# A change to a kernel

A Trainium2 kernel in Tile for eight cores. Each change is traced through the code before it is run; then its result is given, and at the end why.

## The inputs

From the reference program:

~~~python
D_MODEL = 2048
BATCH = 1
SEQ = 256
DEPTH = 1
A_HEADS = 8
A_HEAD_DIM = 128
A_WIDTH = A_HEADS * A_HEAD_DIM
MOBA_BLOCK = 256
MOBA_TOPK = 3
MOBA_Q_CHUNK = 16
REL_BUCKETS = 32
REL_MAX_EXACT = 16
REL_MAX_DIST = 128
B_HEADS = 8
B_KEY_DIM = 128
B_VAL_DIM = 128
B_FWIDTH = B_HEADS * B_KEY_DIM
B_IWIDTH = B_HEADS * B_VAL_DIM
HGRN_CHUNK = 64
D_FF = ((8 * D_MODEL // 3 + 255) // 256) * 256
PLE_DIM = 256
NORM_EPS = 1e-6
IN_SIZES = (A_WIDTH, A_WIDTH, A_WIDTH, B_FWIDTH, B_FWIDTH, B_IWIDTH, B_IWIDTH, D_MODEL, D_MODEL)
IN_WIDTH = sum(IN_SIZES)
kernel_name = "hybrid_moba_hgrn2_gated_block"
_first_inputs = setup_float32
_narrow_inputs = setup_float32
~~~

The reference program's inputs, by name, type and shape, before any split over the cores:

~~~text
x: bfloat16 [1, 256, 2048]
p: bfloat16 [1, 1, 256, 256]
norm_mix: bfloat16 [1, 2048]
w_in: bfloat16 [1, 2048, 11264]
hgrn_norm: bfloat16 [1, 1024]
w_proj_a: bfloat16 [1, 1024, 2048]
w_proj_b: bfloat16 [1, 1024, 2048]
w_out: bfloat16 [1, 2048, 2048]
norm_ffn: bfloat16 [1, 2048]
w_gate_up: bfloat16 [1, 2048, 11264]
w_down: bfloat16 [1, 5632, 2048]
w_ple: bfloat16 [1, 256, 2048]
w_ple_gate: bfloat16 [1, 2048, 2048]
rel_bias: bfloat16 [32, 8]
hgrn_lb_logits: bfloat16 [2, 1024]
norm_final: bfloat16 [2048]
~~~

## The kernel

This version passes the check below. Lines that stand in the diff are not repeated here, as marked.

~~~python
# ... lines 1 to 4 stand in the diff
ALL = ("core_a", "core_b", "hbm")
F32, BF = mybir.dt.float32, mybir.dt.bfloat16
AF, OP = mybir.ActivationFunctionType, mybir.AluOpType
NEG = -1.0e30
EPS = 1e-6
D, S, KT = 2048, 256, 16
FF, FS = 5632, 704
GROUPS = [list(range(8))]
def input_shard_spec():
    return {
        "norm_ffn": (None, ALL),
        "hgrn_norm": (None, ALL),
        "hgrn_lb_logits": (None, ALL),
        "rel_bias": (None, ALL),
        "norm_final": (ALL,),
        "w_proj_a": (None, None, ALL),
        "w_proj_b": (None, None, ALL),
        "w_out": (None, None, ALL),
        "w_down": (None, None, ALL),
        "w_ple": (None, None, ALL),
        "w_ple_gate": (None, None, ALL),
    }
def _bucket_onehot():
    table = np.zeros((33, 384), np.float32)
    for j in range(384):
        n = 255 - j
        if n < 0:
            table[32, j] = 1.0
            continue
        if n < 16:
            b = n
        else:
            b = 16 + int(np.float32(np.log(np.float32(n) / np.float32(16))) / np.float32(math.log(8.0)) * np.float32(16))
            b = min(b, 31)
        table[b, j] = 1.0
    return table
def kernel(tc, ins, outs):
    nc = tc.nc
# ... lines 43 to 64 stand in the diff
            return ps.tile([128, 512], F32, name=name, tag="acc", bufs=4)
# ... lines 66 to 140 stand in the diff
                s = next(sem_i)
                inc = cc.remote_dma_broadcast_einops(dst, src, remote_sem=s, repeat="R p f -> S p R f")
                cc.wait_inc(s, inc, acquire=[dst])
            ones_f = cst.tile([128, 256], F32, name="ones_f")
# ... lines 145 to 151 stand in the diff
            pcol = aux("pcol", [128, 21], BF)
# ... lines 153 to 262 stand in the diff
            V.tensor_scalar(kk[:], f[:], -1.0, 1.0, op0=OP.mult, op1=OP.add)
            B = t1("B")
            V.tensor_tensor_scan(B[:], ones_f[:], lf[:], 0.0, OP.mult, OP.add)
            bst = wk.tile([128, 4, 1], F32, name="bst")
            V.memset(bst[:, 0, :], 0.0)
            V.tensor_copy(bst[:, 1:4, 0], B[:, 63:192:64])
            bl = t1("bl")[:].rearrange("p (n c) -> p n c", n=4)
            V.tensor_tensor(bl, B[:].rearrange("p (n c) -> p n c", n=4), bst[:].to_broadcast([128, 4, 64]), op=OP.subtract)
            eb = t1("eb")
            A.activation(eb[:], bl.rearrange("p n c -> p (n c)"), AF.Exp)
            kd = []
            for n in range(4):
                w = 64 * (n + 1)
                ke = t1(f"ke{n}")[:, 0:w]
                A.activation(ke, B[:, 0:w], AF.Exp, scale=-1.0, bias=bst[:, n, :])
                kn = wk.tile([128, 128 * (n // 2 + 1)], BF, name=f"kn{n}")
                if w % 128:
# ... lines 280 to 293 stand in the diff
                T.matmul(pa0[:, 64 * n:64 * n + 64], kd[n][:, 0:128], qd[:, 64 * n:64 * n + 64], start=True, stop=True)
            for n in (2, 3):
                T.matmul(pa1[:, 64 * (n - 2):64 * (n - 1)], kd[n][:, 128:256], qd[:, 64 * n:64 * n + 64], start=True, stop=True)
            a0 = wk.tile([128, 256], BF, name="a0")
            a1 = wk.tile([128, 128], BF, name="a1")
# ... lines 299 to 448 stand in the diff
~~~

## The check

Each version is built for the chip and then run in the instruction-level simulator with its race detector on. The run must end, and the outputs must be finite and agree with the reference within bounds. A version can fail by a data race, a semaphore race, a deadlock, NaN or inf, wrong values, a read of memory that it has not written, or a refusal by the build. The simulator fills memory that was never written with NaN and refuses most reads of bytes that still belong to an earlier tile. Tile gives a tile its slot at its first write; tiles of one tag take their slots in the order in which the code first writes them, while other ready work may be reordered; a deadlock over slots is found when the kernel is built.

## Change 1, to the kernel above

~~~diff
--- before.py
+++ after.py
@@ -1,4 +1,5 @@
 import math
+from contextlib import ExitStack
 import ml_dtypes
 import numpy as np
 from concourse import bass, mybir
@@ -43,22 +44,23 @@
     out = outs[0]
     V, A, P, T, G = nc.vector, nc.scalar, nc.gpsimd, nc.tensor, nc.sync
     pid = G.partition_id()
+    ET = mybir.EngineType
     c_ident = nc.inline_tensor(np.eye(128).astype(ml_dtypes.bfloat16), name="c_ident")
     c_mask = nc.inline_tensor(np.triu(np.ones((128, 128))).astype(ml_dtypes.bfloat16), name="c_mask")
     c_oh = nc.inline_tensor(_bucket_onehot().astype(ml_dtypes.bfloat16), name="c_oh")
     skew = nc.dram_tensor("skew", [128 * 384], BF)
-    from contextlib import ExitStack
     with ExitStack() as es:
         cst = es.enter_context(tc.sbuf_pool(name="cst", bufs=1))
         wp = es.enter_context(tc.sbuf_pool(name="wp", bufs=1))
         ex = es.enter_context(tc.sbuf_pool(name="ex", bufs=1))
         wk = es.enter_context(tc.sbuf_pool(name="wk", bufs=1))
         ps = es.enter_context(tc.psum_pool(name="ps", bufs=1))
-        ya_all = ex.tile([128, 8, 256], BF, name="ya_all")
+        ya_all = [ex.tile([128, 8, 128], BF, name=f"ya_all{h}") for h in range(2)]
         yb_all = ex.tile([128, 8, 256], BF, name="yb_all")
-        mx_all = ex.tile([128, 8, 512], BF, name="mx_all")
-        h2_all = ex.tile([128, 8, 516], BF, name="h2_all")
-        act_all = [ex.tile([128, 8, 256], BF, name=f"act_all{i}") for i in range(5)]
+        mx_all = [ex.tile([128, 8, 256], BF, name=f"mx_all{h}") for h in range(2)]
+        h2_all = [ex.tile([128, 8, 258], BF, name=f"h2_all{h}") for h in range(2)]
+        a01_all = [ex.tile([128, 8, 256], BF, name=f"a01_all{h}") for h in range(2)]
+        act_all = {i: ex.tile([128, 8, 256], BF, name=f"act_all{i}") for i in (2, 3, 4)}
         rem_all = ex.tile([64, 8, 256], BF, name="rem_all")
         x2_all, fin_all = mx_all, h2_all
         def acc(name):
@@ -66,75 +68,92 @@
         def aux(name, shape, dt=F32):
             return ps.tile(shape, dt, name=name, tag="aux", bufs=4)
         def t1(name):
-            return wk.tile([128, 256], F32, name=name, tag="t1", bufs=10)
+            return wk.tile([128, 256], F32, name=name, tag="t1", bufs=12)
+        def w8(name):
+            return wp.tile([128, 16, 256], BF, name=name, tag="w8", bufs=6)
+        es.enter_context(tc.manual_schedule(engines={ET.PE, ET.Activation, ET.SP, ET.Pool}))
+        A.preload_act_table_set("silu_and_others")
         ident = cst.tile([128, 128], BF, name="ident")
-        G.dma_start(out=ident[:], in_=c_ident[:, :])
+        A.dma_start(out=ident[:], in_=c_ident[:, :])
+        x_sb = wp.tile([128, 2, 2048], BF, name="x_sb", tag="w8", bufs=6)
+        for h in range(2):
+            for t in range(2):
+                G.dma_start(out=x_sb[:, t, 1024 * h:1024 * h + 1024], in_=ins["x"][0, 128 * t:128 * t + 128, 1024 * h:1024 * h + 1024])
         st = cst.tile([21, 128], BF, name="st")
         A.dma_start(out=st[0:16, :], in_=ins["norm_mix"][0, :].rearrange("(k p) -> k p", p=128))
         A.dma_start(out=st[16:18, :], in_=ins["norm_ffn"][0, :].rearrange("(k p) -> k p", p=128))
         A.dma_start(out=st[18:19, :], in_=ins["hgrn_norm"][:, :])
         A.dma_start(out=st[19:21, :], in_=ins["hgrn_lb_logits"][:, :])
-        x_sb = wp.tile([128, 2, 2048], BF, name="x_sb", tag="w8", bufs=6)
-        for h in range(2):
-            for t in range(2):
-                G.dma_start(out=x_sb[:, t, 1024 * h:1024 * h + 1024], in_=ins["x"][0, 128 * t:128 * t + 128, 1024 * h:1024 * h + 1024])
-        w_in = ins["w_in"]
-        def w8(name):
-            return wp.tile([128, 16, 256], BF, name=name, tag="w8", bufs=6)
-        blocks = {}
-        tiles8 = [w8(f"wq{i}") for i in range(4)]
-        order = ["qa", "ka", "va", "fb", "qb", "ib", "gb"]
-        base = {"qa": 0, "ka": 1024, "va": 2048, "qb": 3072, "fb": 4096, "ib": 5120, "gb": 6144}
-        for i, n in enumerate(order):
-            v = tiles8[i // 2][:, :, 128 * (i % 2):128 * (i % 2) + 128]
-            G.dma_start(out=v, in_=w_in[0, :, bass.ds(pid * 128 + base[n], 128)].rearrange("(k p) c -> p k c", p=128))
-            blocks[n] = v
         oh = cst.tile([33, 384], BF, name="oh")
         A.dma_start(out=oh[:], in_=c_oh[:, :])
         rb = cst.tile([32, 1], BF, name="rb")
         A.dma_start(out=rb[:], in_=ins["rel_bias"][:, :])
         mask = cst.tile([128, 128], BF, name="mask")
         A.dma_start(out=mask[:], in_=c_mask[:, :])
-        gate_w = []
-        for i, off in enumerate((7168, 9216)):
-            g = w8(f"wgate{i}")
-            G.dma_start(out=g[:], in_=w_in[0, :, bass.ds(pid * 256 + off, 256)].rearrange("(k p) c -> p k c", p=128))
-            gate_w.append(g)
+        loads = []
+        def load(dst, src):
+            i = G.dma_start(out=dst, in_=src)
+            if len(loads) >= 3:
+                tc.add_manual_dep(i.ins if hasattr(i, "ins") else i, loads[-3].name,
+                                  mybir.DependencyInfo(mybir.DependencyClass.Sync, mybir.DependencyReason.DATA))
+            loads.append(i.ins if hasattr(i, "ins") else i)
+        def load_k(dst, src, parts=2):
+            n = dst.shape[1] // parts
+            for j in range(parts):
+                load(dst[:, n * j:n * j + n, :], src[128 * n * j:128 * n * (j + 1), :].rearrange("(k p) c -> p k c", p=128))
+        w_in = ins["w_in"]
+        base = {"qa": 0, "ka": 1024, "va": 2048, "qb": 3072, "fb": 4096, "ib": 5120, "gb": 6144}
+        blocks, gate_w = {}, {}
+        tiles8 = {}
+        for n, tname, half in (("fb", "fg", 0), ("ga", None, 0), ("gb", "fg", 1), ("qb", "qi", 0), ("ib", "qi", 1),
+                               ("ka", "kq", 0), ("qa", "kq", 1), ("gbt", None, 0), ("va", "va", 0)):
+            if tname is None:
+                off = 7168 if n == "ga" else 9216
+                g = w8(f"w_{n}")
+                load_k(g[:], w_in[0, :, bass.ds(pid * 256 + off, 256)])
+                gate_w[0 if n == "ga" else 1] = g
+                continue
+            if tname not in tiles8:
+                tiles8[tname] = w8(f"w_{tname}")
+            v = tiles8[tname][:, :, 128 * half:128 * half + 128]
+            load_k(v, w_in[0, :, bass.ds(pid * 128 + base[n], 128)])
+            blocks[n] = v
         wpab = w8("wpab")
-        G.dma_start(out=wpab[:, 0:8, :], in_=ins["w_proj_a"][0].rearrange("(k p) c -> p k c", p=128))
-        G.dma_start(out=wpab[:, 8:16, :], in_=ins["w_proj_b"][0].rearrange("(k p) c -> p k c", p=128))
+        load(wpab[:, 8:16, :], ins["w_proj_b"][0].rearrange("(k p) c -> p k c", p=128))
+        load(wpab[:, 0:8, :], ins["w_proj_a"][0].rearrange("(k p) c -> p k c", p=128))
         xres = wk.tile([128, 2, 256], BF, name="xres")
-        G.dma_start(out=xres[:], in_=ins["x"][0, :, bass.ds(pid * 256, 256)].rearrange("(t p) c -> p t c", p=128))
-        p_sb = wk.tile([128, 2, 256], BF, name="p_sb")
-        G.dma_start(out=p_sb[:], in_=ins["p"][0, 0].rearrange("(t p) c -> p t c", p=128))
+        load(xres[:], ins["x"][0, :, bass.ds(pid * 256, 256)].rearrange("(t p) c -> p t c", p=128))
         wo = w8("wo")
-        G.dma_start(out=wo[:], in_=ins["w_out"][0].rearrange("(k p) c -> p k c", p=128))
+        load_k(wo[:], ins["w_out"][0])
         wgu = {}
         for c0, cw in ((0, 320), (320, 384)):
-            for which, off in (("g", 0), ("u", FF)):
-                t = wp.tile([128, 16, cw], BF, name=f"wgu_{which}{c0}")
-                G.dma_start(out=t[:], in_=ins["w_gate_up"][0, :, bass.ds(pid * FS + off + c0, cw)].rearrange("(k p) c -> p k c", p=128))
-                wgu[which, c0] = t
+            t = wp.tile([128, 2, 16, cw], BF, name=f"wgu{c0}")
+            for j in range(2):
+                for which, off in ((0, 0), (1, FF)):
+                    load(t[:, which, 8 * j:8 * j + 8, :], ins["w_gate_up"][0, 1024 * j:1024 * j + 1024, bass.ds(pid * FS + off + c0, cw)].rearrange("(k p) c -> p k c", p=128))
+            wgu[c0] = t
+        p_sb = wk.tile([128, 2, 256], BF, name="p_sb")
+        load(p_sb[:], ins["p"][0, 0].rearrange("(t p) c -> p t c", p=128))
         wple = wp.tile([128, 2, 256], BF, name="wple")
-        G.dma_start(out=wple[:], in_=ins["w_ple"][0].rearrange("(k p) c -> p k c", p=128))
+        load(wple[:], ins["w_ple"][0].rearrange("(k p) c -> p k c", p=128))
         gfin = cst.tile([128, 256], BF, name="gfin")
-        G.dma_start(out=gfin[:], in_=ins["norm_final"][:].unsqueeze(0).to_broadcast([128, 256]))
+        load(gfin[:], ins["norm_final"][:].unsqueeze(0).to_broadcast([128, 256]))
         starts = [0, 128, 320, 448, 576]
         wd_full = []
         wdv = ins["w_down"][0].rearrange("(r f) c -> f r c", f=FS)
         wd_tiles = [w8(f"wd{i}") for i in range(3)]
         for i, s0 in enumerate(starts):
             v = wd_tiles[i // 2][:, 8 * (i % 2):8 * (i % 2) + 8, :]
-            G.dma_start(out=v, in_=wdv[s0:s0 + 128])
+            load(v, wdv[s0:s0 + 128])
             wd_full.append(v)
         wd_rem = wd_tiles[2][:, 8:12, :]
         for par in range(2):
-            G.dma_start(out=wd_rem[64 * par:64 * par + 64], in_=wdv[256:320, par::2, :])
+            load(wd_rem[64 * par:64 * par + 64], wdv[256:320, par::2, :])
         wg = w8("wg")
-        G.dma_start(out=wg[:], in_=ins["w_ple_gate"][0].rearrange("(k p) c -> p k c", p=128))
+        load_k(wg[:], ins["w_ple_gate"][0])
         with tc.collective(
-            replica_groups=GROUPS, sems=12,
-            shared_outs=[t[:] for t in (ya_all, yb_all, mx_all, h2_all, *act_all, rem_all)],
+            replica_groups=GROUPS, sems=17,
+            shared_outs=[t[:] for t in (*ya_all, yb_all, *mx_all, *h2_all, *a01_all, *act_all.values(), rem_all)],
         ) as cc:
             sem_i = iter(cc.sems)
             def gather(dst, src):
@@ -145,7 +164,7 @@
             V.memset(ones_f[:], 1.0)
             ones_b = cst.tile([128, 128], BF, name="ones_b")
             V.memset(ones_b[:], 1.0)
-            neghalf = cst.tile([128, 256], F32, name="neghalf")
+            neghalf = cst.tile([128, 2], F32, name="neghalf")
             V.memset(neghalf[:], -0.5)
             epsc = cst.tile([128, 1], F32, name="epsc")
             V.memset(epsc[:], EPS)
@@ -153,110 +172,82 @@
             T.transpose(pcol[:], st[:], ident[0:21, 0:21])
             cols = cst.tile([128, 21], F32, name="cols")
             V.tensor_copy(cols[:], pcol[:])
+            def pow_rstd(s, name, n):
+                V.tensor_scalar(s, s, 1.0 / D, EPS, op0=OP.mult, op1=OP.add)
+                r = wk.tile([128, n], F32, name=name)
+                P.tensor_tensor(r[:], s, neghalf[:, 0:n], op=OP.pow)
+                return r
+            ssx = wk.tile([128, 4], F32, name="ssx")
+            for h in range(2):
+                for t in range(2):
+                    A.activation(act_all[2][:].rearrange("p r t -> p (r t)")[:, 0:1024], x_sb[:, t, 1024 * h:1024 * h + 1024], AF.Square, accum_out=ssx[:, 2 * h + t:2 * h + t + 1])
+            xT = []
+            for k in range(KT):
+                pt = aux(f"ptx{k}", [128, 256], BF)
+                for t in range(2):
+                    T.transpose(pt[:, 128 * t:128 * t + 128], x_sb[:, t, 128 * k:128 * k + 128], ident[:])
+                xk = wk.tile([128, 256], BF, name=f"xT{k}")
+                V.tensor_scalar(xk[:], pt[:], cols[:, k:k + 1], None, op0=OP.mult)
+                xT.append(xk)
+            sx = wk.tile([128, 2], F32, name="sx")
+            V.tensor_tensor(sx[:], ssx[:, 0:2], ssx[:, 2:4], op=OP.add)
+            rs = pow_rstd(sx[:], "rs", 2)
             rbx = cst.tile([33, 128], BF, name="rbx")
             V.memset(rbx[:], NEG)
             V.tensor_copy(rbx[0:32, :], rb[:].to_broadcast([32, 128]))
             pu = aux("pu", [128, 384])
             T.matmul(pu[:], rbx[:], oh[:], start=True, stop=True)
             u_sb = wk.tile([128, 384], BF, name="u_sb")
-            V.tensor_copy(u_sb[:], pu[:])
+            A.copy(u_sb[:], pu[:])
             A.dma_start(out=skew[:].rearrange("(p w) -> p w", p=128), in_=u_sb[:])
             tmat = wk.tile([128, 256], BF, name="tmat")
             A.dma_start(out=tmat[:], in_=bass.AP(skew[:].tensor, 127, [[383, 128], [1, 256]]))
-            ssx = wk.tile([128, 2], F32, name="ssx")
-            A.activation(act_all[0][:].rearrange("p r t -> p (r t)"), x_sb[:, 0, :], AF.Square, accum_out=ssx[:, 0:1])
-            V.scalar_tensor_tensor(act_all[1][:].rearrange("p r t -> p (r t)"), x_sb[:, 1, :], 1.0, x_sb[:, 1, :], op0=OP.mult, op1=OP.mult, accum_out=ssx[:, 1:2])
-            rs = wk.tile([128, 2], F32, name="rs")
-            A.activation(rs[:], ssx[:], AF.Ln, scale=1.0 / D, bias=epsc[:])
-            A.activation(rs[:], rs[:], AF.Exp, scale=-0.5)
-            xT = []
-            for k in range(KT):
-                pt = aux(f"ptx{k}", [128, 256], BF)
-                for t in range(2):
-                    T.transpose(pt[:, 128 * t:128 * t + 128], x_sb[:, t, 128 * k:128 * k + 128], ident[:])
-                xk = wk.tile([128, 256], BF, name=f"xT{k}")
-                if k % 2:
-                    A.activation(xk[:], pt[:], AF.Copy, scale=cols[:, k:k + 1])
-                else:
-                    V.tensor_scalar(xk[:], pt[:], cols[:, k:k + 1], None, op0=OP.mult)
-                xT.append(xk)
-            def bcast_cols(name, col2):
-                dg = wk.tile([128, 256], F32, name=name + "_dg", tag="dg", bufs=1)
-                for t in range(2):
-                    V.tensor_scalar(dg[:, 128 * t:128 * t + 128], ident[:], col2[:, t:t + 1], None, op0=OP.mult)
-                pb = aux(name + "_ps", [128, 256])
-                T.matmul(pb[:], ones_f[:, 0:128], dg[:], start=True, stop=True)
-                r = wk.tile([128, 256], F32, name=name)
-                V.tensor_copy(r[:], pb[:])
-                return r
-            rbc = bcast_cols("rbc", rs)
             def proj_t(w, name):
                 a = acc(name)
                 for k in range(KT):
                     T.matmul(a[:, 0:256], w[:, k, :], xT[k][:], start=(k == 0), stop=(k == KT - 1))
                 return a
-            def proj_v(w, name):
-                r = []
-                for t in range(2):
-                    a = acc(f"{name}{t}")
-                    for k in range(KT):
-                        T.matmul(a[:, 0:128], xT[k][:, 128 * t:128 * t + 128], w[:, k, :], start=(k == 0), stop=(k == KT - 1))
-                    o = wk.tile([128, 128], BF, name=f"{name}_sb{t}")
-                    A.activation(o[:], a[:, 0:128], AF.Copy, scale=rs[:, t:t + 1])
-                    r.append(o)
-                return r
+            def proj_v(w, name, t):
+                a = acc(f"{name}{t}")
+                for k in range(KT):
+                    T.matmul(a[:, 0:128], xT[k][:, 128 * t:128 * t + 128], w[:, k, :], start=(k == 0), stop=(k == KT - 1))
+                o = wk.tile([128, 128], BF, name=f"{name}_sb{t}")
+                A.activation(o[:], a[:, 0:128], AF.Copy, scale=rs[:, t:t + 1])
+                return o
             def evac_r(a, name, dt):
                 o = t1(name) if dt == F32 else wk.tile([128, 256], dt, name=name)
                 V.tensor_tensor(o[:], a[:, 0:256], rbc[:], op=OP.mult)
                 return o
-            qT = evac_r(proj_t(blocks["qa"], "p_qa"), "qT", BF)
-            kT = evac_r(proj_t(blocks["ka"], "p_ka"), "kT", BF)
-            va = proj_v(blocks["va"], "va")
-            pT = {}
-            yaT = wk.tile([128, 256], BF, name="yaT")
+            dgx = t1("dgx")
             for t in range(2):
-                n = 128 * (t + 1)
-                pl = aux(f"pl{t}", [128, n])
-                T.matmul(pl[:], qT[:, 128 * t:128 * t + 128], kT[:, 0:n], start=True, stop=True)
-                lg = t1(f"lg{t}")[:, 0:n]
-                V.scalar_tensor_tensor(lg, pl[:], 1.0 / math.sqrt(128.0), tmat[:, 256 - n:256], op0=OP.mult, op1=OP.add)
-                nm = wk.tile([128, 1], F32, name=f"nm{t}")
-                V.tensor_reduce(nm[:], lg, mybir.AxisListType.X, OP.max, negate=True)
-                pe = wk.tile([128, n], BF, name=f"pe{t}")
-                sm = wk.tile([128, 1], F32, name=f"sm{t}")
-                A.activation(pe[:], lg, AF.Exp, bias=nm[:], accum_out=sm[:])
-                ri = wk.tile([128, 1], F32, name=f"ri{t}")
-                V.reciprocal(ri[:], sm[:])
-                dg = wk.tile([128, 128], BF, name=f"dga{t}")
-                V.tensor_scalar(dg[:], ident[:], ri[:], None, op0=OP.mult)
-                for k in range(t + 1):
-                    pp = aux(f"pp{t}{k}", [128, 128])
-                    T.matmul(pp[:], pe[:, 128 * k:128 * k + 128], dg[:], start=True, stop=True)
-                    o = wk.tile([128, 128], BF, name=f"pT{t}{k}")
-                    V.tensor_copy(o[:], pp[:])
-                    pT[t, k] = o
-                py = aux(f"py{t}", [128, 128])
-                for k in range(t + 1):
-                    T.matmul(py[:], va[k][:], pT[t, k][:], start=(k == 0), stop=(k == t))
-                V.tensor_copy(yaT[:, 128 * t:128 * t + 128], py[:])
-            gather(ya_all[:], yaT[:])
+                V.tensor_scalar(dgx[:, 128 * t:128 * t + 128], ident[:], rs[:, t:t + 1], None, op0=OP.mult)
+            p_fb = proj_t(blocks["fb"], "p_fb")
+            pb = aux("rbc_ps", [128, 256])
+            T.matmul(pb[:], ones_f[:, 0:128], dgx[:], start=True, stop=True)
+            rbc = wk.tile([128, 256], F32, name="rbc")
+            V.tensor_copy(rbc[:], pb[:])
             lbe = wk.tile([128, 4], F32, name="lbe")
-            V.tensor_tensor(lbe[:, 0:1], cols[:, 20:21], cols[:, 19:20], op=OP.subtract)
-            A.activation(lbe[:, 1:2], lbe[:, 0:1], AF.Exp)
-            V.tensor_scalar(lbe[:, 1:2], lbe[:, 1:2], 1.0, None, op0=OP.add)
-            V.reciprocal(lbe[:, 2:3], lbe[:, 1:2])
-            V.tensor_scalar(lbe[:, 3:4], lbe[:, 2:3], -1.0, 1.0, op0=OP.mult, op1=OP.add)
-            def sig_exp(src, name):
-                e = t1(name + "_e")
-                A.activation(e[:], src[:], AF.Exp, scale=-1.0)
-                V.tensor_scalar(e[:], e[:], 1.0, None, op0=OP.add)
-                s = t1(name)
-                V.reciprocal(s[:], e[:])
-                return s
-            fpre = evac_r(proj_t(blocks["fb"], "p_fb"), "fpre", F32)
-            fsg = sig_exp(fpre, "fsg")
+            V.tensor_tensor(lbe[:, 0:1], cols[:, 19:20], cols[:, 20:21], op=OP.subtract)
+            A.activation(lbe[:, 1:2], lbe[:, 0:1], AF.Tanh, scale=0.5)
+            V.tensor_scalar(lbe[:, 2:3], lbe[:, 1:2], 0.25, 0.75, op0=OP.mult, op1=OP.add)
+            V.tensor_scalar(lbe[:, 3:4], lbe[:, 1:2], -0.25, 0.25, op0=OP.mult, op1=OP.add)
+            fpre = evac_r(p_fb, "fpre", F32)
+            fth = t1("fth")
+            A.activation(fth[:], fpre[:], AF.Tanh, scale=0.5)
+            graw = {}
+            def gate(i):
+                for m in range(2):
+                    a = proj_t(gate_w[i][:, :, 128 * m:128 * m + 128], f"p_g{i}{m}")
+                    graw[i, m] = wk.tile([128, 256], F32, name=f"graw{i}{m}")
+                    V.tensor_tensor(graw[i, m][:], a[:, 0:256], rbc[:], op=OP.mult)
+            gate(0)
+            gpre = evac_r(proj_t(blocks["gb"], "p_gb"), "gpre", F32)
+            gsl = wk.tile([128, 256], F32, name="gsl")
+            A.activation(gsl[:], gpre[:], AF.Silu)
+            V.tensor_scalar(gsl[:], gsl[:], cols[:, 18:19], None, op0=OP.mult)
+            A.preload_act_table_set("natural_log_exp_and_others")
             f = t1("f")
-            V.tensor_scalar(f[:], fsg[:], lbe[:, 3:4], lbe[:, 2:3], op0=OP.mult, op1=OP.add)
+            V.tensor_scalar(f[:], fth[:], lbe[:, 3:4], lbe[:, 2:3], op0=OP.mult, op1=OP.add)
             lf = t1("lf")
             A.activation(lf[:], f[:], AF.Ln)
             kk = t1("kk")
@@ -280,14 +271,11 @@
                     V.memset(kn[:, w:w + 64], 0.0)
                 V.tensor_tensor(kn[:, 0:w], kk[:, 0:w], ke, op=OP.mult)
                 kd.append(kn)
-            qpre = evac_r(proj_t(blocks["qb"], "p_qb"), "qpre", F32)
+            p_qb = proj_t(blocks["qb"], "p_qb")
+            qpre = evac_r(p_qb, "qpre", F32)
             qd = wk.tile([128, 256], BF, name="qd")
             V.tensor_tensor(qd[:], qpre[:], eb[:], op=OP.mult)
-            vb = proj_v(blocks["ib"], "vb")
-            gpre = evac_r(proj_t(blocks["gb"], "p_gb"), "gpre", F32)
-            gsg = sig_exp(gpre, "gsg")
-            gsl = t1("gsl")
-            V.tensor_tensor(gsl[:], gpre[:], gsg[:], op=OP.mult)
+            vb = [proj_v(blocks["ib"], "vb", t) for t in range(2)]
             pa0 = aux("pa0", [128, 256])
             pa1 = aux("pa1", [128, 128])
             for n in range(4):
@@ -299,150 +287,240 @@
             V.tensor_tensor(a0[:, 0:128], pa0[:, 0:128], mask[:], op=OP.mult)
             A.copy(a0[:, 128:256], pa0[:, 128:256])
             V.tensor_tensor(a1[:], pa1[:], mask[:], op=OP.mult)
+            kT = evac_r(proj_t(blocks["ka"], "p_ka"), "kT", BF)
             po = aux("po", [128, 256])
             T.matmul(po[:, 0:128], vb[0][:], a0[:, 0:128], start=True, stop=True)
             T.matmul(po[:, 128:256], vb[0][:], a0[:, 128:256], start=True, stop=False)
             T.matmul(po[:, 128:256], vb[1][:], a1[:], start=False, stop=True)
             osq = wk.tile([128, 256], BF, name="osq")
             A.activation(osq[:], po[:], AF.Square)
+            og = t1("og")
+            V.tensor_tensor(og[:], po[:], gsl[:], op=OP.mult)
+            qT = evac_r(proj_t(blocks["qa"], "p_qa"), "qT", BF)
             pos = aux("pos", [128, 256])
             T.matmul(pos[:], ones_b[:], osq[:], start=True, stop=True)
             oln = t1("oln")
             A.activation(oln[:], pos[:], AF.Ln, scale=1.0 / 128, bias=epsc[:])
             orr = t1("orr")
             A.activation(orr[:], oln[:], AF.Exp, scale=-0.5)
-            og = t1("og")
-            V.scalar_tensor_tensor(og[:], po[:], cols[:, 18:19], gsl[:], op0=OP.mult, op1=OP.mult)
             ybT = wk.tile([128, 256], BF, name="ybT")
             V.tensor_tensor(ybT[:], og[:], orr[:], op=OP.mult)
             gather(yb_all[:], ybT[:])
+            pes, dgs = [], []
+            for t in range(2):
+                n = 128 * (t + 1)
+                pl = aux(f"pl{t}", [128, n])
+                T.matmul(pl[:], qT[:, 128 * t:128 * t + 128], kT[:, 0:n], start=True, stop=True)
+                lg = t1(f"lg{t}")[:, 0:n]
+                V.scalar_tensor_tensor(lg, pl[:], 1.0 / math.sqrt(128.0), tmat[:, 256 - n:256], op0=OP.mult, op1=OP.add)
+                nm = wk.tile([128, 1], F32, name=f"nm{t}")
+                V.tensor_reduce(nm[:], lg, mybir.AxisListType.X, OP.max, negate=True)
+                pe = wk.tile([128, n], BF, name=f"pe{t}")
+                sm = wk.tile([128, 1], F32, name=f"sm{t}")
+                A.activation(pe[:], lg, AF.Exp, bias=nm[:], accum_out=sm[:])
+                ri = wk.tile([128, 1], F32, name=f"ri{t}")
+                V.reciprocal(ri[:], sm[:])
+                dg = wk.tile([128, 128], BF, name=f"dga{t}")
+                V.tensor_scalar(dg[:], ident[:], ri[:], None, op0=OP.mult)
+                pes.append(pe)
+                dgs.append(dg)
+            A.preload_act_table_set("silu_and_others")
+            gate(1)
             gts = {}
+            for i in range(2):
+                gts[i] = wk.tile([128, 2, 256], F32, name=f"gt{i}")
+                for m in range(2):
+                    A.activation(gts[i][:, m, :], graw[i, m][:], AF.Tanh, scale=0.5)
+            pT = {}
+            for t in range(2):
+                for k in range(t + 1):
+                    pp = aux(f"pp{t}{k}", [128, 128])
+                    T.matmul(pp[:], pes[t][:, 128 * k:128 * k + 128], dgs[t][:], start=True, stop=True)
+                    o = wk.tile([128, 128], BF, name=f"pT{t}{k}")
+                    V.tensor_copy(o[:], pp[:])
+                    pT[t, k] = o
+            va = []
+            for t in range(2):
+                va.append(proj_v(blocks["va"], "va", t))
+                py = aux(f"py{t}", [128, 128])
+                for k in range(t + 1):
+                    T.matmul(py[:], va[k][:], pT[t, k][:], start=(k == 0), stop=(k == t))
+                yaT = wk.tile([128, 128], BF, name=f"yaT{t}")
+                V.tensor_copy(yaT[:], py[:])
+                gather(ya_all[t][:], yaT[:])
+            def half(t, h):
+                return t[:, :, 128 * h:128 * h + 128]
+            def v3(t):
+                return t.rearrange("p (m t) -> p m t", m=2)
+            def proj_y(i, h):
+                a = acc(f"p_m{i}{h}")
+                for m in range(2):
+                    for r in range(8):
+                        T.matmul(a[:, 128 * m:128 * m + 128], wpab[:, 8 * i + r, 128 * m:128 * m + 128],
+                                 ya_all[h][:, r, :] if i == 0 else yb_all[:, r, 128 * h:128 * h + 128], start=(r == 0), stop=(r == 7))
+                o = t1(f"mxp{i}{h}")
+                V.scalar_tensor_tensor(v3(o[:]), half(gts[i], h), 1.0, v3(a[:, 0:256]), op0=OP.add, op1=OP.mult)
+                return o
+            mb = [proj_y(1, h) for h in range(2)]
+            xrT = wk.tile([128, 2, 256], BF, name="xrT")
+            pt = aux("p_xr", [128, 512], BF)
             for m in range(2):
+                for t in range(2):
+                    T.transpose(pt[:, 256 * m + 128 * t:256 * m + 128 * t + 128], xres[:, t, 128 * m:128 * m + 128], ident[:])
+            A.copy(xrT[:].rearrange("p m t -> p (m t)"), pt[:])
+            for h in range(2):
+                ma = proj_y(0, h)
+                mx = wk.tile([128, 256], BF, name=f"mx{h}")
+                V.tensor_tensor(mx[:], ma[:], mb[h][:], op=OP.add)
+                gather(mx_all[h][:], mx[:])
+            x1T = wk.tile([128, 2, 256], F32, name="x1T")
+            rs2 = []
+            for h in range(2):
+                hs = slice(128 * h, 128 * h + 128)
+                h2 = wk.tile([128, 258], BF, name=f"h2{h}")
+                x1s = wk.tile([128, 2, 128], BF, name=f"x1s{h}")
+                pss = aux(f"pss{h}", [128, 1])
+                for m in range(2):
+                    a = acc(f"p_x1{m}{h}")
+                    for k in range(KT):
+                        T.matmul(a[:, 0:128], wo[:, k, 128 * m:128 * m + 128], mx_all[h][:, k // 2, 128 * (k % 2):128 * (k % 2) + 128], start=(k == 0), stop=(k == KT - 1))
+                    V.scalar_tensor_tensor(x1T[:, m, hs], a[:, 0:128], 0.5, xrT[:, m, hs], op0=OP.mult, op1=OP.add)
+                    A.activation(x1s[:, m, :], x1T[:, m, hs], AF.Square)
+                    V.tensor_scalar(h2[:, 128 * m:128 * m + 128], x1T[:, m, hs], cols[:, 16 + m:17 + m], None, op0=OP.mult)
+                for m in range(2):
+                    T.matmul(pss[:], x1s[:, m, :], ones_b[:, 0:1], start=(m == 0), stop=(m == 1))
+                V.tensor_copy(h2[:, 256:257], pss[:])
+                V.tensor_tensor(h2[:, 257:258], pss[:], h2[:, 256:257], op=OP.subtract)
+                gather(h2_all[h][:], h2[:])
+            def rstd_of(parts, name):
+                s = wk.tile([128, 1], F32, name=name)
+                V.tensor_reduce(s[:], parts, mybir.AxisListType.XY, OP.add)
+                return pow_rstd(s[:], name + "_r", 1)
+            r2 = wk.tile([128, 256], F32, name="r2")
+            def gu_mm(a, lhs, h, n=128):
+                for k in range(KT):
+                    if h is None:
+                        for q in range(2):
+                            T.matmul(a[0:n, 128 * q:128 * q + 128], lhs(k), h2_all[q][:, k // 2, 128 * (k % 2):128 * (k % 2) + 128], start=(k == 0), stop=(k == KT - 1))
+                    else:
+                        T.matmul(a[0:n, 128 * h:128 * h + 128], lhs(k), h2_all[h][:, k // 2, 128 * (k % 2):128 * (k % 2) + 128], start=(k == 0), stop=(k == KT - 1))
+            def wcol(which, i):
+                w = wgu[0 if i < 2 else 320]
+                c = starts[i] - (0 if i < 2 else 320)
+                return lambda k: w[:, which, k, c:c + 128]
+            def act_of(g, u, r, o, n, name, w):
+                gr = t1(name + "_g")[0:n, 0:w]
+                V.tensor_tensor(gr, g, r[0:n], op=OP.mult)
+                sl = t1(name + "_s")[0:n, 0:w]
+                A.activation(sl, gr, AF.Silu)
+                ur = t1(name + "_u")[0:n, 0:w]
+                V.tensor_tensor(ur, u[0], u[1], op=OP.mult)
+                V.tensor_tensor(o, sl, ur, op=OP.mult)
+            a01 = [wk.tile([128, 256], BF, name=f"a01{h}") for h in range(2)]
+            ar = wk.tile([64, 256], BF, name="act_r")
+            arts = []
+            for h in range(2):
+                hs = slice(128 * h, 128 * h + 128)
+                gu_t = []
                 for i in range(2):
-                    a = proj_t(gate_w[i][:, :, 128 * m:128 * m + 128], f"p_g{i}{m}")
-                    raw = evac_r(a, f"graw{i}{m}", F32)
-                    g = wk.tile([128, 256], F32, name=f"gt{i}{m}")
-                    A.activation(g[:], raw[:], AF.Tanh, scale=0.5)
-                    gts[i, m] = g
-            xrT = wk.tile([128, 2, 256], BF, name="xrT")
+                    g, u = acc(f"p_gg{i}{h}"), acc(f"p_uu{i}{h}")
+                    gu_mm(g, wcol(0, i), h)
+                    gu_mm(u, wcol(1, i), h)
+                    if i == 0:
+                        rs2 = rstd_of(h2_all[h][:, :, 256:258], f"rs2{h}")
+                        dg2 = wk.tile([128, 128], F32, name=f"dg2{h}")
+                        V.tensor_scalar(dg2[:], ident[:], rs2[:], None, op0=OP.mult)
+                        pr2 = aux(f"pr2{h}", [128, 128])
+                        T.matmul(pr2[:], ones_f[:, 0:128], dg2[:], start=True, stop=True)
+                        V.tensor_copy(r2[:, hs], pr2[:])
+                    act_of(g[:, hs], (u[:, hs], r2[:, hs]), r2[:, hs], a01[h][:, 128 * i:128 * i + 128], 128, f"a{i}{h}", 128)
+                gather(a01_all[h][:], a01[h][:])
+                pr = acc(f"p_rem{h}")
+                for k in range(KT):
+                    T.matmul(pr[:, 0:128].rearrange("p (w c) -> p w c", w=2), h2_all[h][:, k // 2, 128 * (k % 2):128 * (k % 2) + 128], wgu[0][:, :, k, 256:320], start=(k == 0), stop=(k == KT - 1))
+                sl = wk.tile([128, 64], F32, name=f"slr{h}")
+                A.activation(sl[:], pr[:, 0:64], AF.Silu, scale=rs2[:])
+                art = wk.tile([128, 64], BF, name=f"art{h}")
+                V.scalar_tensor_tensor(art[:], pr[:, 64:128], rs2[:], sl[:], op0=OP.mult, op1=OP.mult)
+                arts.append(art)
+            def rem_t(h):
+                pt = aux(f"p_art{h}", [64, 128], BF)
+                T.transpose(pt[:], arts[h][:], ident[:])
+                V.tensor_copy(ar[:, 128 * h:128 * h + 128], pt[:])
+            rem2 = wk.tile([128, 4, 256], BF, name="rem2")
+            for i in (2, 3, 4):
+                g, u = acc(f"p_gg{i}"), acc(f"p_uu{i}")
+                gu_mm(g, wcol(0, i), None)
+                if i == 2:
+                    rem_t(0)
+                    rem_t(1)
+                    gather(rem_all[:], ar[:])
+                gu_mm(u, wcol(1, i), None)
+                o = wk.tile([128, 256], BF, name=f"act{i}")
+                act_of(g[:, 0:256], (u[:, 0:256], r2[:]), r2[:], o[:], 128, f"a{i}", 256)
+                gather(act_all[i][:], o[:])
+                if i == 3:
+                    for par in range(2):
+                        A.copy(rem2[64 * par:64 * par + 64], rem_all[:, par::2, :])
             pTt = wk.tile([128, 2, 256], BF, name="pTt")
-            for src, dst, nm_ in ((xres, xrT, "xr"), (p_sb, pTt, "pt")):
-                pt = aux(f"p_{nm_}", [128, 512], BF)
-                for m in range(2):
-                    for t in range(2):
-                        T.transpose(pt[:, 256 * m + 128 * t:256 * m + 128 * t + 128], src[:, t, 128 * m:128 * m + 128], ident[:])
-                A.copy(dst[:].rearrange("p m t -> p (m t)"), pt[:])
+            pt = aux("p_pt", [128, 512], BF)
+            for m in range(2):
+                for t in range(2):
+                    T.transpose(pt[:, 256 * m + 128 * t:256 * m + 128 * t + 128], p_sb[:, t, 128 * m:128 * m + 128], ident[:])
+            A.copy(pTt[:].rearrange("p m t -> p (m t)"), pt[:])
             ple = wk.tile([128, 2, 256], F32, name="ple")
             for t in range(2):
                 a = aux(f"p_ple{t}", [128, 256])
                 for k in range(2):
                     T.matmul(a[:], pTt[:, k, 128 * t:128 * t + 128], wple[:, k, :], start=(k == 0), stop=(k == 1))
                 A.activation(ple[:, t, :], a[:], AF.Copy, scale=0.5)
-            mx = wk.tile([128, 512], BF, name="mx")
-            for m in range(2):
-                parts = []
-                for i, src in enumerate((ya_all, yb_all)):
-                    a = acc(f"p_m{i}{m}")
-                    for r in range(8):
-                        T.matmul(a[:, 0:256], wpab[:, 8 * i + r, 128 * m:128 * m + 128], src[:, r, :], start=(r == 0), stop=(r == 7))
-                    o = t1(f"mxp{i}{m}")
-                    V.scalar_tensor_tensor(o[:], gts[i, m][:], 1.0, a[:, 0:256], op0=OP.add, op1=OP.mult)
-                    parts.append(o)
-                V.tensor_tensor(mx[:, 256 * m:256 * m + 256], parts[0][:], parts[1][:], op=OP.add)
-            gather(mx_all[:], mx[:])
-            def hilo(dst, src):
-                V.tensor_copy(dst[:, 512:514], src)
-                V.tensor_tensor(dst[:, 514:516], src, dst[:, 512:514], op=OP.subtract)
-            x1T = wk.tile([128, 2, 256], F32, name="x1T")
-            h2 = wk.tile([128, 516], BF, name="h2")
-            x1s = wk.tile([128, 2, 256], BF, name="x1s")
-            for m in range(2):
-                a = acc(f"p_x1{m}")
+            x2s = []
+            for h in range(2):
+                hs = slice(128 * h, 128 * h + 128)
+                kts = []
+                for i in (0, 1):
+                    kts += [(wd_full[i][:, r, :], a01_all[h][:, r, 128 * i:128 * i + 128]) for r in range(8)]
+                kts += [(wd_rem[:, r, :], rem2[:, r, hs]) for r in range(4)]
+                for i in (2, 3, 4):
+                    kts += [(wd_full[i][:, r, :], act_all[i][:, r, hs]) for r in range(8)]
+                pd = [acc(f"p_d{m}{h}") for m in range(2)]
+                order = [(j, m) for j in range(44) for m in range(2)] if h == 0 else [(j, m) for m in range(2) for j in range(44)]
+                for j, m in order:
+                    T.matmul(pd[m][:, 0:128], kts[j][0][:, 128 * m:128 * m + 128], kts[j][1], start=(j == 0), stop=(j == 43))
+                x2 = wk.tile([128, 256], BF, name=f"x2{h}")
+                for m in range(2):
+                    V.tensor_tensor(x2[:, 128 * m:128 * m + 128], pd[m][:, 0:128], x1T[:, m, hs], op=OP.add)
+                gather(x2_all[h][:], x2[:])
+                x2s.append(x2)
+            for h in range(2):
+                pn = aux(f"p_x2n{h}", [128, 256], BF)
+                for m in range(2):
+                    T.transpose(pn[:, 128 * m:128 * m + 128], x2s[h][:, 128 * m:128 * m + 128], ident[:])
+                x2n = wk.tile([128, 256], F32, name=f"x2n{h}")
+                A.copy(x2n[:], pn[:])
+                a = acc(f"p_pg{h}")
                 for k in range(KT):
-                    T.matmul(a[:, 0:256], wo[:, k, 128 * m:128 * m + 128], mx_all[:, k // 2, 256 * (k % 2):256 * (k % 2) + 256], start=(k == 0), stop=(k == KT - 1))
-                V.scalar_tensor_tensor(x1T[:, m, :], a[:, 0:256], 0.5, xrT[:, m, :], op0=OP.mult, op1=OP.add)
-                V.tensor_scalar(h2[:, 256 * m:256 * m + 256], x1T[:, m, :], cols[:, 16 + m:17 + m], None, op0=OP.mult)
-                A.activation(x1s[:, m, :], x1T[:, m, :], AF.Square)
-            pss = aux("pss", [128, 2])
-            for t in range(2):
-                for m in range(2):
-                    T.matmul(pss[:, t:t + 1], x1s[:, m, 128 * t:128 * t + 128], ones_b[:, 0:1], start=(m == 0), stop=(m == 1))
-            hilo(h2, pss[:])
-            gather(h2_all[:], h2[:])
-            def rstd_of(parts, name):
-                s = wk.tile([128, 2], F32, name=name)
-                V.tensor_reduce(s[:], parts.rearrange("p r (h t) -> p t h r", h=2), mybir.AxisListType.XY, OP.add)
-                V.tensor_scalar(s[:], s[:], 1.0 / D, EPS, op0=OP.mult, op1=OP.add)
-                r = wk.tile([128, 2], F32, name=name + "_r")
-                P.tensor_tensor(r[:], s[:], neghalf[:, 0:2], op=OP.pow)
-                return r
-            rs2 = rstd_of(h2_all[:, :, 512:516], "rs2")
-            r2 = bcast_cols("r2", rs2)
-            def gu(which, i, name):
-                a = acc(name)
-                w = wgu[which, 0 if i < 2 else 320]
-                c = starts[i] - (0 if i < 2 else 320)
-                for k in range(KT):
-                    T.matmul(a[:, 0:256], w[:, k, c:c + 128], h2_all[:, k // 2, 256 * (k % 2):256 * (k % 2) + 256], start=(k == 0), stop=(k == KT - 1))
-                return a
-            rem_g, rem_u = acc("p_remg"), acc("p_remu")
-            for a, which in ((rem_g, "g"), (rem_u, "u")):
-                for k in range(KT):
-                    T.matmul(a[0:64, 0:256], wgu[which, 0][:, k, 256:320], h2_all[:, k // 2, 256 * (k % 2):256 * (k % 2) + 256], start=(k == 0), stop=(k == KT - 1))
-            def act_of(g, u, n, name):
-                gr = t1(name + "_g")[0:n, :]
-                V.tensor_tensor(gr, g[0:n, 0:256], r2[0:n, :], op=OP.mult)
-                ur = t1(name + "_u")[0:n, :]
-                V.tensor_tensor(ur, u[0:n, 0:256], r2[0:n, :], op=OP.mult)
-                sl = t1(name + "_s")[0:n, :]
-                A.activation(sl, gr, AF.Silu)
-                o = wk.tile([n, 256], BF, name=name)
-                V.tensor_tensor(o[:], sl, ur, op=OP.mult)
-                return o
-            ar = act_of(rem_g, rem_u, 64, "act_r")
-            gather(rem_all[:], ar[:])
-            rem2 = wk.tile([128, 4, 256], BF, name="rem2")
-            for par in range(2):
-                P.tensor_copy(rem2[64 * par:64 * par + 64], rem_all[:, par::2, :])
-            for i in range(5):
-                o = act_of(gu("g", i, f"p_gg{i}"), gu("u", i, f"p_uu{i}"), 128, f"act{i}")
-                gather(act_all[i][:], o[:])
-            pd = [acc(f"p_d{m}") for m in range(2)]
-            kts = [(wd_rem[:, r, :], rem2[:, r, :]) for r in range(4)]
-            for i in range(5):
-                kts += [(wd_full[i][:, r, :], act_all[i][:, r, :]) for r in range(8)]
-            for j, (w, s) in enumerate(kts):
-                for m in range(2):
-                    T.matmul(pd[m][:, 0:256], w[:, 128 * m:128 * m + 128], s, start=(j == 0), stop=(j == len(kts) - 1))
-            x2 = wk.tile([128, 2, 256], BF, name="x2")
-            for m in range(2):
-                V.tensor_tensor(x2[:, m, :], pd[m][:, 0:256], x1T[:, m, :], op=OP.add)
-            gather(x2_all[:], x2[:].rearrange("p m t -> p (m t)"))
-            x2n = wk.tile([128, 2, 256], F32, name="x2n")
-            pn = aux("p_x2n", [128, 512], BF)
-            for t in range(2):
-                for m in range(2):
-                    T.transpose(pn[:, 256 * t + 128 * m:256 * t + 128 * m + 128], x2[:, m, 128 * t:128 * t + 128], ident[:])
-            A.copy(x2n[:].rearrange("p t c -> p (t c)"), pn[:])
-            fin = wk.tile([128, 516], BF, name="fin")
-            ss3 = wk.tile([128, 2], F32, name="ss3")
-            for t in range(2):
-                a = acc(f"p_pg{t}")
-                for k in range(KT):
-                    T.matmul(a[:, 0:256], x2_all[:, k // 2, 256 * (k % 2) + 128 * t:256 * (k % 2) + 128 * t + 128], wg[:, k, :], start=(k == 0), stop=(k == KT - 1))
-                th = t1(f"th{t}")
+                    T.matmul(a[:, 0:256], x2_all[h][:, k // 2, 128 * (k % 2):128 * (k % 2) + 128], wg[:, k, :], start=(k == 0), stop=(k == KT - 1))
+                th = t1(f"th{h}")
                 A.activation(th[:], a[:, 0:256], AF.Tanh, scale=0.5)
-                V.scalar_tensor_tensor(th[:], th[:], 1.0, ple[:, t, :], op0=OP.add, op1=OP.mult)
-                x3 = t1(f"x3{t}")
-                V.tensor_tensor(x3[:], th[:], x2n[:, t, :], op=OP.add)
-                jk = wk.tile([128, 256], BF, name=f"jk{t}")
-                A.activation(jk[:], x3[:], AF.Square, accum_out=ss3[:, t:t + 1])
-                V.tensor_tensor(fin[:, 256 * t:256 * t + 256], x3[:], gfin[:], op=OP.mult)
-            hilo(fin, ss3[:])
-            gather(fin_all[:], fin[:])
-            o_big = wp.tile([128, 2, 2048], BF, name="o_big", tag="w8", bufs=6)
-            rs3 = rstd_of(fin_all[:, :, 512:516], "rs3")
-            for t in range(2):
-                o = o_big[:, t, :].rearrange("p (r c) -> p r c", r=8)
-                V.tensor_scalar(o, fin_all[:, :, 256 * t:256 * t + 256], rs3[:, t:t + 1], None, op0=OP.mult)
-                G.dma_start(out=out[0, 128 * t:128 * t + 128, :].rearrange("p (r c) -> p r c", r=8), in_=o)
+                V.scalar_tensor_tensor(th[:], th[:], 1.0, ple[:, h, :], op0=OP.add, op1=OP.mult)
+                x3 = t1(f"x3{h}")
+                V.tensor_tensor(x3[:], th[:], x2n[:], op=OP.add)
+                fin = wk.tile([128, 258], BF, name=f"fin{h}")
+                ss3 = wk.tile([128, 1], F32, name=f"ss3{h}")
+                jk = t1(f"jk{h}")
+                A.activation(jk[:], x3[:], AF.Square, accum_out=ss3[:])
+                V.tensor_tensor(fin[:, 0:256], x3[:], gfin[:], op=OP.mult)
+                V.tensor_copy(fin[:, 256:257], ss3[:])
+                V.tensor_tensor(fin[:, 257:258], ss3[:], fin[:, 256:257], op=OP.subtract)
+                gather(fin_all[h][:], fin[:])
+            for h in range(2):
+                rs3 = rstd_of(fin_all[h][:, :, 256:258], f"rs3{h}")
+                o_big = wp.tile([128, 8, 256], BF, name=f"o_big{h}", tag="w8o", bufs=2)
+                for q in range(2):
+                    rq = slice(4 * q, 4 * q + 4)
+                    if q == 0:
+                        V.tensor_scalar(o_big[:, rq, :], fin_all[h][:, rq, 0:256], rs3[:], None, op0=OP.mult)
+                    else:
+                        A.activation(o_big[:, rq, :], fin_all[h][:, rq, 0:256], AF.Copy, scale=rs3[:])
+                    G.dma_start(out=out[0, 128 * h:128 * h + 128, 1024 * q:1024 * q + 1024].rearrange("p (r c) -> p r c", r=4), in_=o_big[:, rq, :])
~~~

### Trace

1. The diff, hunk by hunk.
 - Imports: `ExitStack` moves to the top.
 - Exchange pool: `ya_all`, `mx_all`, `h2_all` are split in two; `a01_all` replaces `act_all` 0 and 1.
 - Helpers: `t1` goes from 10 to 12 slots; PE, Activation, SP and Pool get a manual order.
 - Loads: new order through `w8`, chained by manual dependencies; `wgu` becomes two tiles; `sems` goes from 12 to 17.
 - First norm: `neghalf` shrinks to 2 columns, `rs` comes from a Pool pow, `rbc` from `dgx`.
 - Branch B goes before A; `graw`, `gsl` are new tiles; gates use Tanh and Silu.
 - Mixing, x1, FFN, down projection and final stage are split by token half; `gu_mm` is new; output goes through a new tag `w8o`, two slots.

2. Are there enough semaphores? Gathers: yb 1, ya 2, mx 2, h2 2, a01 2, rem 1, act 3, x2 2, fin 2. The sum is 17, and `sems=17` matches.

3. Can the `w8` slots deadlock? First writes: `x_sb`, `w_fg`, `w_ga`, `w_qi`, `w_kq`, `w_gbt`, then `w_va`, `wpab`, `wo`, `wd0` to `wd2`, `wg`. `w_va` waits for the transposes and Squares of `x_sb`, which need early loads and no gathered data. `wpab` and `wo` follow the ga and fb/gb projections; `wd0`, `wd1`, `wd2` follow qi, kq, gbt; `wg` follows the va projection. None of these projections needs a gathered tile. No cycle forms.

4. Do the twelve `t1` slots suffice? `dgx, fpre, fth, gpre, f, lf, kk, B, bl, eb, ke0, ke1` fill twelve. `ke2` takes the slot of `dgx`, freed by the `rbc_ps` matmul. Later `mxp10` and `mxp11` stay live beside two more, and each `act_of` takes three. This closes. For PSUM, `acc` 4 and `aux` 4 make the eight banks; `pa0, pa1, po, pos` fill `aux`, and `pl0` follows the reads of `pa0`.

5. Can a remote write hit `mx_all` while it is still read as mixing input? A peer sends `x2` only after `act_all[4]` from every core. A core produces that after `h2_all`, hence after the PE read both `mx_all` halves in its fixed order. `fin` into `h2_all` likewise follows every core's `x2`. The early Square scratch in `act_all[2]` precedes the local `rs`, on which every later send depends. These uses are ordered.

6. Does anything break in the accumulation groups? `proj_y` finishes m=0 before m=1 starts, so its second clear meets finished data. `pd[0]` and `pd[1]` are separate tiles, so separate banks. `pss` is one group. The case `h is None` in `gu_mm` is different: `for k in range(KT)` encloses `for q in range(2)`, with columns `128 * q:128 * q + 128` of one tile `a`, and `start=(k == 0)`.
 - k=0, q=0 clears the bank bits and writes columns 0 to 127.
 - k=0, q=1 starts too. The Trainium skill's PSUM page says that such a first matmul clears the written bits of the whole 2 KiB bank in its quadrants.
 - k=1, q=0 has `start=False` and finds its bits clear, so it overwrites the k=0 product.
 - k=8 adds in both halves, and k=15 ends with columns 0 to 127 holding k=1..15 only.
 So one sixteenth of the contraction is lost for tokens 0 to 127, in gate and up of blocks 2, 3 and 4. Were the program to run on a chip, it would give finite wrong values.

7. Does the new set of tiles fit? Bytes per partition, with small tiles taken at 32-byte grain.
 - `cst`: 256+256+768+32+256+512+1024+256+32+32+96+256 = 3776.
 - `wp`: `w8` 6×8192 = 49152; `wgu` 20480+24576 = 45056; `wple` 1024; `w8o` 2×4096 = 8192. Sum 103424.
 - `ex`: ya 4096, yb 4096, mx 8192, h2 2×4128 = 8256, a01 8192, act 12288, rem 4096. Sum 49216.
 - `t1`: 12×1024 = 12288.

8. The rest of `wk`:
 - `xres`, `p_sb`, `xT`: 10240; `u_sb`, `tmat`: 1280; `rbc`, `gsl`: 2048.
 - `graw` four at 1024 and `gt` two at 2048: 8192.
 - `bst`, `kn`: 1568; `qd`, `vb`, `a0`, `a1`, `osq`, `ybT`: 2816; `qT`, `kT`: 1024.
 - `pe`, `dga`, `pT`, `va`, `yaT`: 3072.
 - `xrT`, `mx`, `x1T`, `h2`, `x1s`: 6208.
 - `r2`, `a01`, `ar`, `dg2`, `slr`, `art`: 4352.
 - `rem2`, `act2` to `act4`, `pTt`, `ple`, `x2`, `x2n`, `fin`: 10816.
 - About twenty one-to-four-column statistics: about 640.
 Sum about 52256. Total: 3776+103424+49216+12288+52256 = 220960.

9. Against which limit? The Trainium skill's SBUF page gives 224 KiB active per partition on trn2, about 208 KiB usable after the descriptor scratch, that is 212992 bytes. The total is about 7968 bytes over. Can names share a slot? The loop tiles `xT{k}` are kept in a list in a pool with `bufs=1` and all stay live, so each name needs its own slot. The same count on the old code: `wp` and `ex` 144448, `t1` 10240, `cst` 4768, `wk` about 47200, together about 206700, below 212992. The passing version thus agrees with this limit. The growth comes chiefly from `w8o` (8192; the old `o_big` reused a `w8` slot), `graw` 4096, `t1` 2048 and `gsl` 1024.

10. Are the new operands legal? `A.copy` of `rem_all` and the Activation Copy with `scale=rs3[:]` read and write SBUF. The Pool pow touches SBUF only. `o_big` is read only after both quarters are written. No fault here.

11. Two faults remain. The space overrun is met when the pools are laid out, before any instruction runs, and holds on every schedule provided the scratch is reserved. The interleaved groups of step 6 would show only in a run. The forecast is a refusal by the build for lack of SBUF space, with the interleaved groups next should the limit prove larger.

Verdict before the run: the build refuses it (chance of passing: 14 in 100).

### Result

The version was refused by the build.

~~~text
ValueError: Not enough space for pool "wk" with 63.03125 kb per partition, max_allocated=0 in MemoryType.SB. There was 55.09375 kb per partition left
Pool allocated at kernel.py:68
~~~

## Trying a fix

Steps 9 and 11 found this: "wk" needs 63.03125 kb, 55.09375 kb is left, so 8128 bytes are missing. Tag `w8o` takes 8192; `o_big` returns to `w8`, as before the change. Step 6's interleaved groups are mended too, by finishing one column half before the other.

~~~diff
--- before.py
+++ after.py
@@ -399,10 +399,7 @@
             r2 = wk.tile([128, 256], F32, name="r2")
             def gu_mm(a, lhs, h, n=128):
-                for k in range(KT):
-                    if h is None:
-                        for q in range(2):
-                            T.matmul(a[0:n, 128 * q:128 * q + 128], lhs(k), h2_all[q][:, k // 2, 128 * (k % 2):128 * (k % 2) + 128], start=(k == 0), stop=(k == KT - 1))
-                    else:
-                        T.matmul(a[0:n, 128 * h:128 * h + 128], lhs(k), h2_all[h][:, k // 2, 128 * (k % 2):128 * (k % 2) + 128], start=(k == 0), stop=(k == KT - 1))
+                for q in (range(2) if h is None else (h,)):
+                    for k in range(KT):
+                        T.matmul(a[0:n, 128 * q:128 * q + 128], lhs(k), h2_all[q][:, k // 2, 128 * (k % 2):128 * (k % 2) + 128], start=(k == 0), stop=(k == KT - 1))
             def wcol(which, i):
                 w = wgu[0 if i < 2 else 320]
@@ -517,5 +514,5 @@
             for h in range(2):
                 rs3 = rstd_of(fin_all[h][:, :, 256:258], f"rs3{h}")
-                o_big = wp.tile([128, 8, 256], BF, name=f"o_big{h}", tag="w8o", bufs=2)
+                o_big = wp.tile([128, 8, 256], BF, name=f"o_big{h}", tag="w8", bufs=6)
                 for q in range(2):
                     rq = slice(4 * q, 4 * q + 4)
~~~

Without `w8o`, 56416 + 8192 = 64608 bytes are left for the 64544 of "wk", a margin of 64. The two `o_big` tiles take `w8` slots long after `wpab` and `wo` were last read, so no cycle over slots forms. Each half of a `gu_mm` tile now ends before the next clear. The thin margin, the manual order and the cross-core ordering have not yet been tried by a run and remain the risks. Chance of passing: 66 in 100.

The patched version passed the check.

The pass confirms the space cure: with `w8o` gone, "wk" fits beside the other pools. The patch cures the fault for the check, and the regrouped `gu_mm` cures step 6's groups by the same run, though neither hunk was tested alone; the patched version was not run on a chip. It gives up only the output's own two slots and the alternation of the halves per `k`; the split by token half stays.

## Why change 1 failed

The deciding rule is in the message: a pool must fit in what the pools before it leave per partition. In a pool with `bufs=1`, every tile name outside a shared tag has a slot of its own. Before the change the output tile reused a `w8` slot, `t1` had ten slots, and `graw` and `gsl` took their slots from `t1`, which kept the kernel under the limit.

The second fault has its own rule, from the Trainium skill's PSUM page: a matmul with `start` clears the written bits of its whole bank in its quadrants, so a group still open there overwrites its sum with its next product. The older `gu` had one matmul per `k` over all 256 columns, so nothing cleared its bits midway.

On a chip. The build refuses this version, so no program exists and nothing reaches a chip.

The trace in hindsight. The verdict was right, for the right cause. Steps 7 to 9 decided it: `wk` as counted, 12288 + 52256, equals the reported size to the byte.

One number in step 9 is off: "about 7968 bytes over"; the message gives 64544 − 56416 = 8128. The counted pools plus the reported remainder make 212832, so 160 bytes of the trace's limit of 212992 were not available to these pools; the message does not say what holds them.

The result settles the doubt in step 11 about the reserve. Step 6's lost first product is a second fault, which no run showed, as the build refused the version first; by the PSUM page's clearing rule it stands, and the patched version does not have it. Steps 2, 4 and 5 hold.

Step 10 is right that its operands are legal, but its sentence "`o_big` is read only after both quarters are written" is false: the `G.dma_start` stands inside the loop over `q` and sends each quarter right after that quarter is written. No fault comes of it, since each DMA reads only its own `o_big[:, rq, :]`. Step 1 calls `graw` and `gsl` new tiles; tiles of both names existed before under tag `t1`, and only their own slots in `wk` are new.

To carry over. When a change moves a tile out of a shared tag into a tag of its own, or splits shared scratch into named tiles in a pool with `bufs=1`, add up every pool in bytes against the usable space per partition. When two column groups of one PSUM tile are interleaved, check whether the second `start` clears the first's bits.
